# A change to a kernel

A Trainium2 kernel in Tile. Each change is traced through the code before it is run; then its result is given, and at the end why.

## The inputs

From the reference program:

~~~python
D_MODEL = 1024
BATCH = 1
SEQ = 1024
DEPTH = 1
ATT_HEAD_DIM = 64
ATT_HEADS = (D_MODEL // 2) // ATT_HEAD_DIM
ATT_W = ATT_HEADS * ATT_HEAD_DIM
IDX_HEADS = 4
IDX_DIM = 64
TOPK_MAX = 256
Q_BLOCK = 128
HG_KDIM = 128
HG_VDIM = 128
HG_HEADS = (D_MODEL // 2) // HG_VDIM
HG_W = HG_HEADS * HG_VDIM
HG_CHUNK = 64
MIX_W = ATT_W + HG_W
D_FF = 4 * D_MODEL
ROPE_THETA = 10000.0
ALPHA = (2.0 * DEPTH) ** 0.25
BETA = (8.0 * DEPTH) ** -0.25
LN_EPS = 1e-5
RMS_EPS = 1e-6
SPLIT_SIZES = (ATT_W, ATT_W, ATT_W,
               IDX_HEADS * IDX_DIM, IDX_DIM, IDX_HEADS,
               HG_HEADS * HG_KDIM, HG_HEADS * HG_KDIM,
               HG_W, HG_W)
N_IN_COLS = sum(SPLIT_SIZES)
kernel_name = "hymba_dsa_hgrn2_deepnorm"
_drawn_inputs = setup_inputs
def setup_inputs(seed: int = 0) -> dict:
    key = jax.random.key(seed)
    ks = jax.random.split(key, 12)
    f32 = jnp.float32
    x = jax.random.normal(ks[0], (BATCH, SEQ, D_MODEL), f32)
    w_in = jax.random.normal(ks[1], (DEPTH, D_MODEL, N_IN_COLS), f32) * D_MODEL ** -0.5
    w_o = jax.random.normal(ks[2], (DEPTH, MIX_W, D_MODEL), f32) * (MIX_W ** -0.5 * BETA)
    lb_logits = jax.random.normal(ks[3], (DEPTH + 1, HG_HEADS, HG_KDIM), f32) * 0.5
    hg_norm_g = 1.0 + 0.02 * jax.random.normal(ks[4], (DEPTH, HG_HEADS, HG_VDIM), f32)
    ln1_g = 1.0 + 0.02 * jax.random.normal(ks[5], (DEPTH, D_MODEL), f32)
    ln1_b = 0.02 * jax.random.normal(ks[6], (DEPTH, D_MODEL), f32)
    w_up = jax.random.normal(ks[7], (DEPTH, D_MODEL, D_FF), f32) * D_MODEL ** -0.5
    w_down = jax.random.normal(ks[8], (DEPTH, D_FF, D_MODEL), f32) * (D_FF ** -0.5 * BETA)
    ln2_g = 1.0 + 0.02 * jax.random.normal(ks[9], (DEPTH, D_MODEL), f32)
    ln2_b = 0.02 * jax.random.normal(ks[10], (DEPTH, D_MODEL), f32)
    return {"x": x, "w_in": w_in, "w_o": w_o, "lb_logits": lb_logits, "hg_norm_g": hg_norm_g,
            "ln1_g": ln1_g, "ln1_b": ln1_b, "w_up": w_up, "w_down": w_down,
            "ln2_g": ln2_g, "ln2_b": ln2_b}
def setup_inputs(seed=0):
    import zlib
    import numpy as np
    out = dict(_drawn_inputs(seed))
    spreads = {}
    factors = {}
    for name, (base, spread) in spreads.items():
        noise = np.random.default_rng([zlib.crc32(name.encode()), seed]).standard_normal(out[name].shape)
        drawn = base * np.exp(spread * noise) if base else spread * noise
        out[name] = __import__('jax').numpy.asarray(drawn.astype(out[name].dtype))
    for name, factor in factors.items():
        out[name] = (out[name] * factor).astype(out[name].dtype)
    return out
~~~

## The kernel

This version passes the check below.

~~~python
from contextlib import ExitStack
import concourse.bass as bass
import concourse.tile as tile
from concourse import mybir
from concourse._compat import with_exitstack
F32 = mybir.dt.float32
F32R = mybir.dt.float32r
I32 = mybir.dt.int32
U8 = mybir.dt.uint8
I8 = mybir.dt.int8
F16 = mybir.dt.float16
AF = mybir.ActivationFunctionType
OP = mybir.AluOpType
AX = mybir.AxisListType
PSUM = bass.MemoryType.PSUM
DRAM = bass.MemoryType.DRAM
S = 1024
DM = 1024
P = 128
NT = S // P
NK = DM // P
H = 8
HD = 64
IH = 4
GH = 4
DFF = 4096
TOPK = 256
ALPHA = 2.0 ** 0.25
LN_EPS = 1e-5
RMS_EPS = 1e-6
NEG = -1.0e30
OUTCAST = -1.0e38
HUGE = 3.0e38
CQ, CK, CV, CI, CHQ, CHF, CHI, CHG = 0, 512, 1024, 1536, 1860, 2372, 2884, 3396
NI = 324
TC = {"schedule_with_timeline_sim": True}
@with_exitstack
def layer(ctx, tc, x, w_in, w_o, lb_logits, hg_norm_g, ln1_g, ln1_b, w_up, w_down, ln2_g, ln2_b,
          rope_tab, turn_tab, ident_c, causal_c, level_c, block_c, out, probe=None):
    nc = tc.nc
    PE, ACT, DVE, POOL = nc.tensor, nc.scalar, nc.vector, nc.gpsimd
    def dma(dst, src):
        return nc.sync.dma_start(dst, src)
    def rows(ap, c0, c1, k0, nk):
        return ap[k0 * P:(k0 + nk) * P, c0:c1].rearrange("(a p) n -> p a n", p=P)
    def spread(ap, n):
        return bass.AP(tensor=ap.tensor, offset=ap.offset, ap=[[0, P], [1, n]])
    w_in, w_o, w_up, w_down, x = w_in[0], w_o[0], w_up[0], w_down[0], x[0]
    out = out[0]
    base = ctx.enter_context(tc.tile_pool(name="base", bufs=1))
    psum = ctx.enter_context(tc.tile_pool(name="psum", bufs=1, space=PSUM))
    dram = ctx.enter_context(tc.tile_pool(name="dram", bufs=1, space=DRAM))
    def bank(tag, bufs, shape=(P, 512), name="ps"):
        return psum.tile(list(shape), F32, name=name, tag=tag, bufs=bufs)
    def mm_bank(shape=(P, 512)):
        return bank("mm", 4, shape)
    def tr_bank(shape=(P, 4, P)):
        return bank("tr", 2, shape)
    def ou_bank(shape=(P, 512)):
        return bank("ou", 2, shape)
    ident = base.tile([P, P], F32, name="ident")
    dma(ident, ident_c)
    def xt_tile():
        return base.tile([P, 4, NK, P], F32R, name="xt", tag="xt", bufs=4)
    def split_out(hi, lo, src, eng=None):
        first = ACT.activation(hi, src, AF.Copy)
        (eng or DVE).tensor_tensor(lo, src, hi.bitcast(F32), op=OP.subtract)
        return first
    def behind(a, b):
        tc.add_manual_dep(a.ins, b.ins.name, mybir.DependencyInfo(
            mybir.DependencyClass.Sync, mybir.DependencyReason.DATA), reason="order of the work")
    lo_count = [0]
    def weight(srcs, shape, pool_every=2, after=None, halves=False, pool=None):
        raw = (pool or base).tile([P] + shape, F32, name="wraw", tag="wraw", bufs=4 if pool else 2)
        off = 0
        for s in srcs:
            n = s.shape[-1]
            if len(shape) == 2:
                dma(raw[:, :, off:off + n], s)
            else:
                dma(raw[:, off:off + n], s)
            off += n
        w = base.tile([P, 2] + shape, F32R, name="w", tag="w", bufs=5)
        lo_count[0] += 1
        eng = POOL if pool_every and lo_count[0] % pool_every == 0 else DVE
        if halves:
            for a in range(shape[0]):
                hi, lo = [w[:, i, a].rearrange("p (x h d) -> p x h d", x=2, d=32) for i in range(2)]
                split_out(hi, lo, raw[:, a].rearrange("p (h x d) -> p x h d", x=2, d=32), eng)
            return w
        hi = split_out(w[:, 0], w[:, 1], raw, eng)
        if after is not None:
            behind(hi, after)
        return w
    def mm3(ps, ah, al, bh, bl, first, last):
        PE.matmul(ps, ah, bh, start=first, stop=False)
        PE.matmul(ps, ah, bl, start=False, stop=False)
        PE.matmul(ps, al, bh, start=False, stop=last)
    XH = [xt_tile(), xt_tile()]
    XL = [xt_tile(), xt_tile()]
    es_s = ctx.enter_context(ExitStack())
    s_pool = es_s.enter_context(tc.tile_pool(name="s_pool", bufs=1, reuse_waits="tile"))
    score = [s_pool.tile([P, P * (3 + j)], F32, name=f"score{j}") for j in range(6)]
    causal = s_pool.tile([P, 2 * P], F32, name="causal")
    es_t = ctx.enter_context(ExitStack())
    tk = es_t.enter_context(tc.tile_pool(name="tk", bufs=1, reuse_waits="tile"))
    es_a0 = ctx.enter_context(ExitStack())
    a0 = es_a0.enter_context(tc.tile_pool(name="a0", bufs=1, reuse_waits="tile"))
    cs = a0.tile([P, NT, 3, 32], F32, name="cs")
    es_x = ctx.enter_context(ExitStack())
    xp = es_x.enter_context(tc.tile_pool(name="xp", bufs=1, reuse_waits="tile", side="right"))
    es_k = ctx.enter_context(ExitStack())
    def turn_x(t):
        xn = xp.tile([P, DM], F32, name="xn", bufs=5)
        dma(xn, x[t * P:(t + 1) * P, :])
        for g in range(2):
            ps = tr_bank()
            for i in range(4):
                PE.transpose(ps[:, i], xn[:, (4 * g + i) * P:(4 * g + i + 1) * P], ident)
            split_out(XH[t // 4][:, t % 4, 4 * g:4 * g + 4, :], XL[t // 4][:, t % 4, 4 * g:4 * g + 4, :], ps)
    def in_weights(segs, pool_every=1, pool=None):
        n = sum(b - a for a, b in segs)
        return [weight([rows(w_in, a, b, 2 * kp, 2) for a, b in segs], [2, n], pool_every, pool=pool) for kp in range(4)]
    def natural(segs, evac, ws=None):
        n = sum(b - a for a, b in segs)
        ws = ws or in_weights(segs)
        for pr in range(4):
            ps = [mm_bank((P, n)) for _ in range(2)]
            for k in range(NK):
                w = ws[k // 2]
                for i in range(2):
                    t = 2 * pr + i
                    mm3(ps[i], XH[t // 4][:, t % 4, k, :], XL[t // 4][:, t % 4, k, :],
                        w[:, 0, k % 2, :], w[:, 1, k % 2, :], k == 0, k == NK - 1)
            for i in range(2):
                evac(2 * pr + i, ps[i])
            yield
    def turned(c0, dst):
        ws = [weight([rows(w_in, c0, c0 + 512, 2 * kp, 2)], [2, 512], 1, halves=True) for kp in range(4)]
        for g in range(2):
            for i in range(2):
                ps = [mm_bank() for _ in range(2)]
                for k in range(NK):
                    w = ws[k // 2]
                    for b in range(2):
                        sl = slice((2 * b + g) * P, (2 * b + g + 1) * P)
                        mm3(ps[b].rearrange("p (t n) -> p t n", t=4), w[:, 0, k % 2, sl], w[:, 1, k % 2, sl],
                            XH[i][:, :, k, :], XL[i][:, :, k, :], k == 0, k == NK - 1)
                n = slice(i * 512, (i + 1) * 512)
                for b in range(2):
                    u = kq.tile([P, 512], F32, name="ru", bufs=2)
                    v = kq.tile([P, 512], F32, name="rv", bufs=2)
                    DVE.tensor_tensor(u, ps[b], tab[:, 0, n], op=OP.mult)
                    DVE.tensor_tensor(v, ps[1 - b], tab[:, 1, n], op=OP.mult)
                    POOL.tensor_tensor(u, u, v, op=OP.add if b else OP.subtract)
                    parts = kq.tile([P, 2, 512], F32R, name="rparts", bufs=2)
                    split_out(parts[:, 0], parts[:, 1], u)
                    for j in range(2):
                        dma(dst[j, 4 * g:4 * g + 4, b, :, n], parts[:, j].bitcast(F32))
                yield
    def transposed(segs, evac):
        ws = [weight([rows(w_in, a, b, 2 * kp, 2) for a, b in segs], [2, 512], 1) for kp in range(4)]
        for c in range(4):
            ps = [mm_bank() for _ in range(2)]
            for k in range(NK):
                w = ws[k // 2]
                sl = slice(c * P, (c + 1) * P)
                for i in range(2):
                    mm3(ps[i].rearrange("p (t n) -> p t n", t=4), w[:, 0, k % 2, sl], w[:, 1, k % 2, sl],
                        XH[i][:, :, k, :], XL[i][:, :, k, :], k == 0, k == NK - 1)
            for i in range(2):
                evac(c, i, ps[i])
            yield
    first, irs = [], {}
    iqs = ikh = ikl = iw = None
    def idx_evac(t, ps):
        nonlocal iqs, ikh, ikl, iw
        pv = ps[:, :320].rearrange("p (h b d) -> p h b d", h=5, b=2)
        t1 = a0.tile([P, 5, 2, 32], F32, name="rope1", bufs=2)
        t2 = a0.tile([P, 5, 2, 32], F32, name="rope2", bufs=2)
        DVE.tensor_tensor(t1, pv, cs[:, t, 0:1, :].unsqueeze(1).to_broadcast([P, 5, 2, 32]), op=OP.mult)
        for b in range(2):
            DVE.tensor_tensor(t2[:, :, b, :], pv[:, :, 1 - b, :], cs[:, t, 1 + b:2 + b, :].to_broadcast([P, 5, 32]),
                              op=OP.mult)
        if t == 0:
            iqs = a0.tile([P, IH, 768], F32R, name="iqs")
            ikh = a0.tile([P, S], F32R, name="ikh")
            ikl = a0.tile([P, S], F32R, name="ikl")
            iw = a0.tile([P, NT, IH], F32, name="iw")
        rr = a0.tile([P, 5, 2, HD], F32, name="ir", bufs=4)
        for i, eng in enumerate((DVE, POOL)):
            eng.tensor_tensor(rr[:, :, i].rearrange("p h (b d) -> p h b d", b=2), t1, t2, op=OP.add)
        rr = rr.rearrange("p h i d -> p h (i d)")
        first.append(ACT.activation(iw[:, t, :], ps[:, 320:324], AF.Copy, scale=0.0625))
        irs[t] = rr
    def turn_idx(t):
        rr, sl = irs.pop(t), slice(t * P, (t + 1) * P)
        tp = tr_bank((P, P))
        PE.transpose(tp, rr[:, 4], ident)
        split_out(ikh[:, sl], ikl[:, sl], tp)
        if t >= 2:
            sq = slice((t - 2) * P, (t - 1) * P)
            tp = tr_bank()
            for h in range(IH):
                PE.transpose(tp[:, h], rr[:, h], ident)
            ACT.activation(iqs[:, :, sq], tp, AF.Copy)
            DVE.tensor_tensor(iqs[64:, :, sq], tp[64:], iqs[64:, :, sq].bitcast(F32), op=OP.subtract)
    turn_x(0)
    turn_x(1)
    ws = in_weights([(CI, CI + NI)], 2, xp)
    dma(cs, rope_tab)
    ig = natural([(CI, CI + NI)], idx_evac, ws)
    for pr in range(4):
        if pr < 3:
            turn_x(2 * pr + 2)
            turn_x(2 * pr + 3)
        next(ig)
        if pr:
            turn_idx(2 * pr - 2)
            turn_idx(2 * pr - 1)
    es_x.close()
    kq = es_k.enter_context(tc.tile_pool(name="kq", bufs=1, reuse_waits="tile", side="right"))
    tab = kq.tile([P, 2, S], F32, name="tab")
    behind(dma(tab, turn_tab), first[5])
    behind(dma(causal, causal_c), first[7])
    def logits():
        turn_idx(6)
        turn_idx(7)
        for j in range(6):
            t = j + 2
            W = P * (t + 1)
            for h in range(IH):
                for c0 in range(0, W, 512):
                    n = min(512, W - c0)
                    ps = ou_bank()
                    PE.matmul(ps[:, :n], iqs[:, h, j * P:(j + 1) * P], ikh[:, c0:c0 + n], start=True, stop=False)
                    PE.matmul(ps[:, :n], iqs[:, h, j * P:(j + 1) * P], ikl[:, c0:c0 + n], start=False, stop=True)
                    sl = slice(c0, c0 + n)
                    r = kq.tile([P, 512], F32, name="relu", bufs=2)
                    ACT.activation(r[:, :n], ps[:, :n], AF.Relu)
                    if h == 0:
                        DVE.tensor_scalar(score[j][:, sl], r[:, :n], iw[:, t, h:h + 1], None, op0=OP.mult)
                    else:
                        DVE.scalar_tensor_tensor(score[j][:, sl], r[:, :n], iw[:, t, h:h + 1], score[j][:, sl],
                                                 op0=OP.mult, op1=OP.add)
                yield
            POOL.affine_select(score[j][:, t * P:], score[j][:, t * P:], pattern=[[-1, P]], compare_op=OP.is_ge,
                               fill=OUTCAST, base=0, channel_multiplier=1)
    qd = dram.tile([2, H, 2, 32, S], F32, name="qd")
    kd = dram.tile([2, H, 2, 32, S], F32, name="kd")
    vd = dram.tile([S, 512], F32, name="vd")
    NB = 4
    junk = tk.tile([P, S], U8, name="junk")
    equal = tk.tile([P, S], F16, name="equal")
    pos = tk.tile([P, S], F16, name="pos")
    thr = tk.tile([P, 6], F32, name="thr")
    rest = tk.tile([P, 6], F32, name="rest")
    wide = [P * (3 + j) for j in range(6)]
    def reach(j, at, op, res):
        DVE.tensor_scalar(junk[:, :wide[j]], score[j], at, 0.0, op0=op, op1=OP.add, accum_out=res)
    def topk_counts():
        cnt = tk.tile([P, NB], F32, name="cnt")
        cand = tk.tile([P, NB], I32, name="cand")
        acc = tk.tile([P, NB], I32, name="acc")
        cur = thr[:, :NB].bitcast(I32)
        for j in range(NB):
            reach(j, 0.0, OP.is_ge, cnt[:, j:j + 1])
        DVE.tensor_scalar(cur, cnt, float(TOPK), -1.0, op0=OP.is_lt, op1=OP.mult)
        yield
        for b in range(30, -1, -1):
            DVE.tensor_scalar(cand, cur, 1 << b, None, op0=OP.bitwise_xor)
            for j in range(NB):
                reach(j, cand[:, j:j + 1].bitcast(F32), OP.is_ge, cnt[:, j:j + 1])
            DVE.tensor_scalar(acc, cnt, float(TOPK), None, op0=OP.is_ge)
            DVE.copy_predicated(cur, acc, cand)
            yield
    def topk_signs():
        n = 6 - NB
        sjunk = tk.tile([P, S], I8, name="sjunk")
        cnt = tk.tile([P, n], F32, name="scnt")
        cand = tk.tile([P, n], I32, name="scand")
        cur = tk.tile([P, n], I32, name="scur")
        acc = tk.tile([P, n], I32, name="sacc")
        need = tk.tile([P, n], F32, name="need")
        for j in range(n):
            DVE.memset(need[:, j:j + 1], float(2 * TOPK - wide[NB + j]))
        def signs(bias):
            for j in range(n):
                ACT.activation(sjunk[:, :wide[NB + j]], score[NB + j], AF.Sign,
                               bias=0.0 if bias is None else bias[:, j:j + 1], scale=1.0,
                               accum_out=cnt[:, j:j + 1])
        signs(None)
        DVE.tensor_tensor(cnt, cnt, need, op=OP.is_lt)
        DVE.tensor_scalar(cur, cnt, -1.0, None, op0=OP.mult)
        DVE.tensor_scalar(cur, cur, -(1 << 31), None, op0=OP.bitwise_xor)
        yield
        for b in range(30, -1, -1):
            DVE.tensor_scalar(cand, cur, 1 << b, None, op0=OP.bitwise_xor)
            signs(cand.bitcast(F32))
            DVE.tensor_tensor(acc, cnt, need, op=OP.is_ge)
            DVE.copy_predicated(cur, acc, cand)
            yield
        t = thr[:, NB:]
        DVE.tensor_scalar(t.bitcast(I32), cur, -(1 << 31), None, op0=OP.bitwise_xor)
        least = tk.tile([P, n], F32, name="least")
        for j in range(n):
            w = wide[NB + j]
            reach(NB + j, t[:, j:j + 1], OP.is_gt, cnt[:, j:j + 1])
            for c in range(0, w, 512):
                hide = tk.tile([P, 512], F32, name="hide")[:, :min(512, w - c)]
                sc = score[NB + j][:, c:min(w, c + 512)]
                DVE.tensor_scalar(hide, sc, t[:, j:j + 1], HUGE, op0=OP.is_le, op1=OP.mult)
                DVE.tensor_tensor_reduce(hide, hide, sc, 1.0, least[:, j:j + 1] if c else HUGE, op0=OP.add,
                                         op1=OP.min, accum_out=least[:, j:j + 1])
            yield
        DVE.tensor_scalar(acc, cnt, float(TOPK), None, op0=OP.is_ge)
        DVE.copy_predicated(t, acc, least)
        yield
    def select(js):
        for j in js:
            w = wide[j]
            reach(j, thr[:, j:j + 1], OP.is_gt, rest[:, j:j + 1])
            DVE.tensor_scalar(rest[:, j:j + 1], rest[:, j:j + 1], -1.0, float(TOPK), op0=OP.mult, op1=OP.add)
            DVE.tensor_scalar(equal[:, :w], score[j], thr[:, j:j + 1], None, op0=OP.is_equal)
            DVE.tensor_tensor_scan(pos[:, :w], equal[:, :w], equal[:, :w], 0.0, op0=OP.add, op1=OP.max)
            DVE.scalar_tensor_tensor(equal[:, :w], pos[:, :w], rest[:, j:j + 1], equal[:, :w], op0=OP.is_le,
                                     op1=OP.mult)
            DVE.scalar_tensor_tensor(score[j], score[j], thr[:, j:j + 1], equal[:, :w], op0=OP.is_gt, op1=OP.add)
            DVE.tensor_scalar(score[j], score[j], -1.0, -NEG, op0=OP.add, op1=OP.mult)
            yield
    def topk_a():
        yield from topk_counts()
        yield from select(range(NB))
    def topk_b():
        yield from topk_signs()
        yield from select(range(NB, 6))
    level = block = normg = lbs = oml = None
    def hgrn_consts():
        nonlocal level, block, normg, lbs, oml
        level = a1.tile([P, 5, 32], U8, name="level")
        levelf = a1.tile([P, 5, 32], F32, name="levelf")
        dma(levelf, level_c)
        DVE.tensor_copy(level, levelf)
        block = a1.tile([P, 32], F32, name="block")
        dma(block, block_c)
        normg = a1.tile([P, 512], F32, name="normg")
        dma(normg, spread(hg_norm_g, 512))
        lbs = a1.tile([P, 2, GH], F32, name="lbs")
        oml = a1.tile([P, GH], F32, name="oml")
        raw = a1.tile([8, P], F32, name="lbraw")
        dma(raw, lb_logits.rearrange("r h k -> (r h) k"))
        ps = tr_bank((P, 8))
        PE.transpose(ps, raw, ident[:8, :8])
        e = a1.tile([P, 2, GH], F32, name="lbe")
        m = a1.tile([P, GH], F32, name="lbm")
        ACT.activation(e.rearrange("p r h -> p (r h)"), ps, AF.Copy)
        DVE.tensor_tensor(m, e[:, 0], e[:, 1], op=OP.max)
        DVE.tensor_tensor(e, e, m.unsqueeze(1).to_broadcast([P, 2, GH]), op=OP.subtract)
        ACT.activation(e, e, AF.Exp)
        DVE.tensor_tensor(m, e[:, 0], e[:, 1], op=OP.add)
        DVE.reciprocal(m, m)
        DVE.tensor_tensor(lbs[:, 0], e[:, 0], m, op=OP.mult)
        DVE.tensor_scalar(oml, lbs[:, 0], -1.0, 1.0, op0=OP.mult, op1=OP.add)
    def hi_evac(t, ps):
        ACT.activation(HI[:, t, :], ps, AF.Copy)
    hgp = {}
    def hgrn_evac(pair):
        def evac(c, half, ps):
            h = 2 * pair + c // 2
            if c % 2 == 0:
                q = a1.tile([P, 4, P], F32, name="hgq", bufs=5)
                ACT.activation(q.rearrange("p c n -> p (c n)"), ps, AF.Copy)
                hgp[h, half, "q"] = q
            else:
                f = a1.tile([P, 512], F32, name="hgf", bufs=3)
                ACT.activation(f, ps, AF.Sigmoid)
                POOL.tensor_scalar(f, f, oml[:, h:h + 1], lbs[:, 0, h:h + 1], op0=OP.mult, op1=OP.add)
                hgp[h, half, "f"] = f
        return evac
    state = {}
    def rms_scale(ss, n, eps):
        POOL.tensor_scalar(ss, ss, 1.0 / n, eps, op0=OP.mult, op1=OP.add)
        POOL.tensor_tensor(ss, ss, mhalf[:, :1].to_broadcast(list(ss.shape)), op=OP.pow)
    mhalf = base.tile([P, 1], F32, name="mhalf")
    POOL.memset(mhalf, -0.5)
    def hgrn_unit(h, half):
        hg_bank = tr_bank if h % 2 else ou_bank
        q, f = hgp.pop((h, half, "q")), hgp.pop((h, half, "f"))
        kk = a1.tile([P, 4, P], F32, name="hgk", bufs=4)
        kf = kk.rearrange("p c n -> p (c n)")
        qf = q.rearrange("p c n -> p (c n)")
        tot = a1.tile([P, 512], F32, name="hgt", bufs=4)
        A = hgA[half]
        D = a1.tile([P, 4, 32], F32, name="hgD", bufs=4)
        POOL.tensor_scalar(kf, f, -1.0, 1.0, op0=OP.mult, op1=OP.add)
        hs = slice(h * P, (h + 1) * P)
        T, off = [f], 0
        for li in range(7):
            n = 256 >> li
            t2 = T[-1].rearrange("p (b two) -> p b two", two=2)
            T.append(tot[:, off:off + n])
            POOL.tensor_tensor(T[-1], t2[:, :, 0], t2[:, :, 1], op=OP.mult)
            off += n
        def blocks(m, n, at, by):
            lv = hg_bank((P, 4, n))
            for c in range(4):
                for i in at:
                    PE.matmul(lv[i:i + m, c], kk[:, c, i:i + m], q[:, c, i + by:i + by + n], start=True, stop=True)
            return lv
        lv = blocks(32, 32, range(0, P, 32), 0)
        DVE.tensor_tensor(qf, qf, f, op=OP.mult)
        DVE.tensor_tensor(D, lv, block.unsqueeze(1).to_broadcast([P, 4, 32]), op=OP.mult)
        yield
        for li in range(7):
            m = 1 << li
            nb = 256 // m
            if li < 5:
                lv = blocks(32, 32, range(0, P, 32), 0)
            else:
                lv = blocks(m, m, range(0, P, 2 * m), m)
            t2 = T[li].rearrange("p (b two) -> p b two", two=2)
            qv = qf.rearrange("p (b two m) -> p b two m", two=2, m=m)
            kv = kf.rearrange("p (b two m) -> p b two m", two=2, m=m)
            DVE.tensor_tensor(qv[:, :, 1, :], qv[:, :, 1, :], t2[:, :, 0:1].to_broadcast([P, nb, m]), op=OP.mult)
            DVE.tensor_tensor(kv[:, :, 0, :], kv[:, :, 0, :], t2[:, :, 1:2].to_broadcast([P, nb, m]), op=OP.mult)
            if li < 5:
                DVE.copy_predicated(D, level[:, li:li + 1, :].to_broadcast([P, 4, 32]), lv)
            if li == 4:
                for i in range(0, P, 32):
                    POOL.tensor_copy(A[i:i + 32, :, i:i + 32], D[i:i + 32])
            if li > 4:
                for i in range(0, P, 2 * m):
                    ACT.activation(A[i:i + m, :, i + m:i + 2 * m], lv[i:i + m], AF.Copy)
            yield
        T = T[-1]
        tp = hg_bank((P, 4, P))
        for c in range(4):
            PE.transpose(tp[:, c], kk[:, c], ident)
        kt = a1.tile([P, 4, P], F32, name="hgkt", bufs=1)
        ACT.activation(kt, tp, AF.Copy)
        U = hg_bank((P, 4, P))
        nu = 4 if half == 0 else 3
        for c in range(nu):
            PE.matmul(U[:, c], kt[:, c], HI[:, 4 * half + c, hs], start=True, stop=True)
        st = []
        for c in range(4):
            st.append(state.get(h))
            if c < nu:
                s = a1.tile([P, P], F32, name="hgst", bufs=9)
                if state.get(h) is None:
                    DVE.tensor_copy(s, U[:, c])
                else:
                    DVE.scalar_tensor_tensor(s, state[h], T[:, c:c + 1], U[:, c], op0=OP.mult, op1=OP.add)
                state[h] = s
        yield
        o = hg_bank((P, 4, P))
        for c in range(4):
            PE.matmul(o[:, c], A[:, c], HI[:, 4 * half + c, hs], start=True, stop=st[c] is None)
            if st[c] is not None:
                PE.matmul(o[:, c], q[:, c], st[c], start=False, stop=True)
        ss = a1.tile([P, 4], F32, name="hgss", bufs=4)
        for c in range(4):
            sq = a1.tile([P, P], F32, name="hgsq", bufs=2)
            ACT.activation(sq, o[:, c], AF.Square, accum_out=ss[:, c:c + 1])
        rms_scale(ss, P, RMS_EPS)
        for c in range(4):
            DVE.scalar_tensor_tensor(HI[:, 4 * half + c, hs], o[:, c], ss[:, c:c + 1], normg[:, hs],
                                     op0=OP.mult, op1=OP.mult)
        yield
    def hgrn():
        live = []
        for n in range(25):
            if n % 5 == 0 and n // 5 < GH:
                live.append(zip(hgrn_unit(n // 5, 0), hgrn_unit(n // 5, 1)))
            for u in live:
                next(u, None)
            yield
    def v_evac(t, ps):
        r = a1.tile([P, 512], F32, name="vr", bufs=1)
        ACT.activation(r, ps, AF.Copy)
        dma(vd[t * P:(t + 1) * P, :], r)
    def gates(pair, pool, **kw):
        c0 = CHG + 256 * pair
        ws = [weight([rows(w_in, c0, c0 + 256, 4 * kp, 4)], [4, 256], 1) for kp in range(2)]
        for q in range(4):
            ps = [mm_bank((P, 256)) for _ in range(2)]
            for k in range(NK):
                w = ws[k // 4]
                for i in range(2):
                    t = 2 * q + i
                    mm3(ps[i], XH[t // 4][:, t % 4, k, :], XL[t // 4][:, t % 4, k, :],
                        w[:, 0, k % 4, :], w[:, 1, k % 4, :], k == 0, k == NK - 1)
            for i in range(2):
                hv = HI[:, 2 * q + i, 256 * pair:256 * pair + 256]
                g = pool.tile([P, 256], F32, name="gate", bufs=2, **kw)
                ACT.activation(g, ps[i], AF.Sigmoid)
                DVE.tensor_tensor(g, g, ps[i], op=OP.mult)
                POOL.tensor_tensor(hv, hv, g, op=OP.mult)
            yield
    def hgrn_cols(pair):
        return [(c + h * P, c + (h + 1) * P) for h in (2 * pair, 2 * pair + 1) for c in (CHQ, CHF)]
    groups = {1: lambda: turned(CK, kd), 5: lambda: turned(CQ, qd),
              9: lambda: natural([(CHI, CHI + 512)], hi_evac),
              13: lambda: transposed(hgrn_cols(0), hgrn_evac(0)),
              17: lambda: transposed(hgrn_cols(1), hgrn_evac(1)),
              21: lambda: natural([(CV, CV + 512)], v_evac),
              25: lambda: gates(0, a1)}
    def even(gen, a, b, n):
        return gen, {at: n * (at - a) // (b - a) for at in range(a + 1, b + 1)}, b
    side = [even(logits(), 0, 2, 25), even(topk_a(), 2, 18, 36), even(topk_b(), 2, 22, 38),
            (hgrn(), {15: 4, 16: 5, 17: 9, 18: 10, 19: 14, 20: 15, 21: 21, 22: 25}, 22)]
    done = [0] * len(side)
    for at in range(1, 29):
        if at in groups:
            g = groups[at]()
        if at == 9:
            es_k.close()
            es_a0.close()
            es_h = ctx.enter_context(ExitStack())
            h_pool = es_h.enter_context(tc.tile_pool(name="h_pool", bufs=1, reuse_waits="tile", side="right"))
            HI = h_pool.tile([P, NT, 512], F32, name="HI")
            es_a1 = ctx.enter_context(ExitStack())
            a1 = es_a1.enter_context(tc.tile_pool(name="a1", bufs=1, reuse_waits="tile"))
            hgA = [a1.tile([P, 4, P], F32, name=f"hgA{i}") for i in range(2)]
            for i in range(2):
                POOL.memset(hgA[i], 0.0)
            hgrn_consts()
        next(g, None)
        for i, (gen, upto, end) in enumerate(side):
            while done[i] < upto.get(at, 0):
                next(gen, None)
                done[i] += 1
            if at == end:
                for _ in gen:
                    pass
        if probe and "score" in probe and at == 2:
            for j in range(6):
                dma(probe["score"][j * P:(j + 1) * P, :P * (3 + j)], score[j])
    if probe and "hgo" in probe:
        for t in range(NT):
            dma(probe["hgo"][t * P:(t + 1) * P, :], HI[:, t, :])
    if probe and "bias" in probe:
        for j in range(6):
            dma(probe["bias"][j * P:(j + 1) * P, :P * (3 + j)], score[j])
    g1 = gates(1, base, tag="wraw")
    next(g1)
    es_a1.close()
    es_t.close()
    MH, ML = [None] * 2, [None] * 2
    def turn_hg():
        for t in range(NT):
            if t % 4 == 0:
                MH[t // 4], ML[t // 4] = xt_tile(), xt_tile()
            ps = tr_bank()
            for i in range(4):
                PE.transpose(ps[:, i], HI[:, t, i * P:(i + 1) * P], ident)
            split_out(MH[t // 4][:, t % 4, 4:, :], ML[t // 4][:, t % 4, 4:, :], ps)
            yield
    es_b = ctx.enter_context(ExitStack())
    qp = es_b.enter_context(tc.tile_pool(name="qp", bufs=1, reuse_waits="tile"))
    bp = es_b.enter_context(tc.tile_pool(name="bp", bufs=1, reuse_waits="tile"))
    scale = HD ** -0.5
    PT, LAG, FT = 8, 2, 5
    pairs, probs, parts = {}, {}, {}
    def fetch(hp, after=None):
        qs = qp.tile([P, 2, S], F32R, name="qs", bufs=2)
        for j in range(2):
            dma(qs[j * HD:(j + 1) * HD].bitcast(F32), qd[j, 2 * hp:2 * hp + 2].rearrange("h x d s -> (x d) h s"))
        ks = []
        for hh in range(2):
            ks.append(base.tile([P, 2, S], F32R, name="ks", tag="w", bufs=5))
            for r in range(2):
                d = dma(ks[hh][r * HD:(r + 1) * HD].bitcast(F32), kd[:, 2 * hp + hh].rearrange("j x d s -> (x d) j s"))
                if after is not None:
                    behind(d, after)
        va = bq.tile([P, NT, P], F32, name="va", bufs=2) if hp else bp.tile([P, NT, P], F32, name="va0")
        dma(va, vd[:, hp * P:(hp + 1) * P].rearrange("(t p) n -> p t n", p=P))
        pairs[hp] = {"ks": ks, "qs": qs, "va": va}
    def scores(hp, t):
        ks, qs = pairs[hp]["ks"], pairs[hp]["qs"]
        W = P * (t + 1)
        mask = causal[:, P:] if t == 0 else causal if t == 1 else score[t - 2]
        cuts = 1 if W <= 512 else 2
        n = W // cuts
        if "sums" not in pairs[hp]:
            pairs[hp]["sums"] = bp.tile([P, NT, 2], F32, name="sums", bufs=2)
        sums = pairs[hp]["sums"][:, t]
        mx = bp.tile([P, 2, 2], F32, name="mx", bufs=4)
        nm = bp.tile([P, 2], F32, name="nm", bufs=4)
        pr = [bp.tile([P, S], F32, name="pr", bufs=4) if t > 3 else bp.tile([P, 512], F32, name="prs", bufs=4)
              for _ in range(2)]
        for hh in range(2):
            for ci in range(cuts):
                c = slice(ci * n, (ci + 1) * n)
                ps = mm_bank()
                PE.matmul(ps[:, :n], qs[:, hh, t * P:(t + 1) * P], ks[hh][:, 0, c], start=True, stop=False)
                PE.matmul(ps[:, :n], qs[:, hh, t * P:(t + 1) * P], ks[hh][:, 1, c], start=False, stop=True)
                DVE.tensor_tensor_reduce(pr[hh][:, c], ps[:, :n], mask[:, c], 1.0, mx[:, 0, hh:hh + 1] if ci else -HUGE,
                                         op0=OP.add, op1=OP.max, accum_out=mx[:, ci, hh:hh + 1])
        POOL.tensor_scalar(nm, mx[:, cuts - 1], -scale, None, op0=OP.mult)
        for hh in range(2):
            pairs[hp]["last"] = ACT.activation(pr[hh][:, :W], pr[hh][:, :W], AF.Exp, bias=nm[:, hh:hh + 1],
                                               scale=scale, accum_out=sums[:, hh:hh + 1])
        probs[hp, t] = pr
    def turn(hp, m, c):
        parts[hp, m, c] = []
        for hh in range(2):
            pt = bp.tile([P, 2, 2, P], F32, name="pt", bufs=PT)
            tp = tr_bank((P, 2, 2, P))
            n = 4 if c < m else 3
            for i in range(2):
                for g in range(2 * c, 2 * c + 2 if c < m or i else 2 * c + 1):
                    PE.transpose(tp[:, g % 2, i], probs[hp, 2 * m + i][hh][:, g * P:(g + 1) * P], ident)
            if c < m:
                cp = [(pt.rearrange("p g t n -> p (g t n)"), tp.rearrange("p g t n -> p (g t n)"))]
            else:
                cp = [(pt[:, 0], tp[:, 0]), (pt[:, 1, 1], tp[:, 1, 1])]
            for d, u in cp:
                if hh:
                    ACT.activation(d, u, AF.Copy)
                else:
                    DVE.tensor_copy(d, u)
            parts[hp, m, c].append(pt)
    def gather(n, hp, m, c):
        half, i = divmod(2 * m, 4)
        if c == 0 and i == 0:
            pairs[hp]["o", half] = ou_bank((P, 4, P))
        o, va, pt = pairs[hp]["o", half], pairs[hp]["va"], parts.pop((hp, m, c))
        for g in (0, 1) if c < m else (1, 0):
            for hh in range(2):
                sl = slice(hh * HD, (hh + 1) * HD)
                lhs = va[:, 2 * c + g, sl]
                if m == 0:
                    if g == 1:
                        PE.matmul(o[sl, i], va[:, 0, sl], pt[hh][:, 0, 0], start=True, stop=True)
                    PE.matmul(o[sl, i + 1], lhs, pt[hh][:, g, 1], start=g == 1, stop=g == 0)
                elif c < m or g == 0:
                    PE.matmul(o[sl, i:i + 2], lhs, pt[hh][:, g], start=c == 0 and g == 0, stop=c == m)
                else:
                    PE.matmul(o[sl, i + 1], lhs, pt[hh][:, 1, 1], start=False, stop=False)
        if c == m and i == 2:
            sums = pairs[hp]["sums"][:, 4 * half:4 * half + 4]
            wide = bq.tile([P, 4, 2, HD], F32, name="wide", bufs=2)
            DVE.reciprocal(sums, sums)
            POOL.tensor_copy(wide, sums.unsqueeze(3).to_broadcast([P, 4, 2, HD]))
            late.append((n, hp, half, o, wide))
    late = []
    def normalise(due, hp, half, o, wide):
        ps = tr_bank()
        for i in range(4):
            PE.matmul(ps[:, i], wide[:, i].rearrange("p h d -> p (h d)"), ident, start=True, stop=True)
        r = bq.tile([P, 4, P], F32, name="recip", bufs=2)
        ACT.activation(r, ps, AF.Copy)
        DVE.tensor_tensor(r, o, r, op=OP.mult)
        split_out(MH[half][:, :, hp, :], ML[half][:, :, hp, :], r, POOL)
    units = [(hp, m) for hp in range(H // 2) for m in (0, 2, 1, 3)]
    plan, before = [], []
    for u, (hp, m) in enumerate(units):
        turns = [("turn", hp, m, c) for c in range(m + 1)]
        plan += [("scores", hp, 2 * m)] + before[:len(before) // 2]
        plan += [("scores", hp, 2 * m + 1)] + before[len(before) // 2:]
        before = turns
    plan += before
    turned_ = [p for p in plan if p[0] == "turn"]
    fetch(0)
    hgt = turn_hg()
    next(g1)
    nt = ns = 0
    for n, (kind, hp, *u) in enumerate(plan):
        if kind == "scores":
            scores(hp, *u)
            if ns < 4:
                next(hgt)
                next(hgt)
            if ns < 2:
                next(g1)
            if ns == 4:
                for _ in hgt:
                    pass
                es_h.close()
                bq = es_b.enter_context(tc.tile_pool(name="bq", bufs=1, reuse_waits="tile", side="right"))
            if (ns == 4 or ns > 8 and u[0] == FT) and hp < 3:
                fetch(hp + 1, pairs[hp]["last"])
            ns += 1
        else:
            turn(hp, *u)
            nt += 1
            if nt > LAG:
                gather(nt, *turned_[nt - 1 - LAG][1:])
                if late and late[0][0] + 2 <= nt:
                    normalise(*late.pop(0))
    for p in turned_[nt - LAG:]:
        gather(nt, *p[1:])
    for u in late:
        normalise(*u)
    last = pairs[3]["last"]
    es_b.close()
    es_s.close()
    fp = ctx.enter_context(tc.tile_pool(name="fp", bufs=1, reuse_waits="tile"))
    ACC = fp.tile([P, NT, DM], F32, name="ACC")
    def ln_consts(g, b):
        gt = fp.tile([P, DM], F32, name="lng")
        bt = fp.tile([P, DM], F32, name="lnb")
        dma(gt, spread(g, DM))
        dma(bt, spread(b, DM))
        return gt, bt
    def layer_norm(t, gb, cuts, engs, then=None):
        st = fp.tile([P, 2, 6], F32, name="bst", bufs=2)
        mv = fp.tile([P, 2], F32, name="bmv", bufs=2)
        for i in range(2):
            DVE.bn_stats(st[:, i], ACC[:, t, i * 512:(i + 1) * 512])
        DVE.bn_aggr(mv, st)
        rms_scale(mv[:, 1:2], 1, LN_EPS)
        ranges = [slice(i * DM // cuts, (i + 1) * DM // cuts) for i in range(cuts)]
        for c in ranges:
            DVE.scalar_tensor_tensor(ACC[:, t, c], ACC[:, t, c], mv[:, 0:1], gb[0][:, c], op0=OP.subtract, op1=OP.mult)
        for c, eng in zip(ranges, engs):
            if eng is DVE:
                DVE.scalar_tensor_tensor(ACC[:, t, c], ACC[:, t, c], mv[:, 1:2], gb[1][:, c], op0=OP.mult, op1=OP.add)
            else:
                ACT.mul(ACC[:, t, c], ACC[:, t, c], mv[:, 1:2])
                POOL.tensor_tensor(ACC[:, t, c], ACC[:, t, c], gb[1][:, c], op=OP.add)
            if then:
                then(c)
    ln1 = ln_consts(ln1_g, ln1_b)
    NH, NL = [None] * 2, [None] * 2
    def turn_x1(half, ts):
        if NH[half] is None:
            NH[half], NL[half] = xt_tile(), xt_tile()
        for t in ts:
            for g in range(2):
                ps = tr_bank()
                for i in range(4):
                    PE.transpose(ps[:, i], ACC[:, 4 * half + t, (4 * g + i) * P:(4 * g + i + 1) * P], ident)
                split_out(NH[half][:, t, 4 * g:4 * g + 4, :], NL[half][:, t, 4 * g:4 * g + 4, :], ps)
    for half in range(2):
        cs_ = slice(half * 512, half * 512 + 512)
        ws = [weight([rows(w_o, half * 512, half * 512 + 512, 2 * kp, 2)], [2, 512], 1, after=last) for kp in range(4)]
        for prt in range(4):
            ps = [mm_bank() for _ in range(2)]
            for k in range(NK):
                for i in range(2):
                    t = 2 * prt + i
                    mm3(ps[i], MH[t // 4][:, t % 4, k, :], ML[t // 4][:, t % 4, k, :],
                        ws[k // 2][:, 0, k % 2, :], ws[k // 2][:, 1, k % 2, :], k == 0, k == NK - 1)
            for i in range(2):
                t = 2 * prt + i
                xr = fp.tile([P, 512], F32, name="xr", bufs=3)
                dma(xr, x[t * P:(t + 1) * P, cs_])
                DVE.scalar_tensor_tensor(ACC[:, t, cs_], xr, ALPHA, ps[i], op0=OP.mult, op1=OP.add)
                if half == 1:
                    layer_norm(t, ln1, 1, [POOL])
            if half == 1 and prt in (1, 2):
                turn_x1(0, (2 * prt - 2, 2 * prt - 1))
    if probe and "x1" in probe:
        for t in range(NT):
            dma(probe["x1"][t * P:(t + 1) * P, :], ACC[:, t])
    ln2 = ln_consts(ln2_g, ln2_b)
    ND = DFF // P
    CH = 2
    NC = ND // CH
    wus, wds, hs_ = {}, {}, {}
    def up_weights(c):
        wus[c] = [weight([w_up[:, (c * CH + d) * P:(c * CH + d + 1) * P].rearrange("(a p) n -> p a n", p=P)],
                         [NK, P]) for d in range(CH)]
    def down_weights(c):
        wds[c] = [weight([w_down[(c * CH + d) * P:(c * CH + d + 1) * P, :]], [DM]) for d in range(CH)]
    def up(c, half):
        for d in range(CH):
            ps = ou_bank()
            for k in range(NK):
                mm3(ps.rearrange("p (t n) -> p t n", t=4), wus[c][d][:, 0, k], wus[c][d][:, 1, k],
                    NH[half][:, :, k, :], NL[half][:, :, k, :], k == 0, k == NK - 1)
            r = fp.tile([P, 512], F32, name="r", bufs=2)
            ACT.activation(r, ps, AF.Relu)
            h2 = fp.tile([P, 512], F32, name="h2", bufs=2)
            POOL.tensor_tensor(h2, r, r, op=OP.mult)
            ht = fp.tile([P, 2, 512], F32R, name="ht", bufs=8)
            split_out(ht[:, 0], ht[:, 1], h2)
            hs_[c, half, d] = ht
    def down(cs):
        for t in range(NT):
            for g in range(2):
                gs = slice(g * 512, (g + 1) * 512)
                ts = slice((t % 4) * P, (t % 4 + 1) * P)
                ps = mm_bank()
                cd = [(c, d) for c in cs for d in range(CH)]
                for c, d in cd:
                    ht = hs_[c, t // 4, d]
                    mm3(ps, ht[:, 0, ts], ht[:, 1, ts], wds[c][d][:, 0, gs], wds[c][d][:, 1, gs],
                        (c, d) == cd[0], (c, d) == cd[-1])
                if cs[0] == 0:
                    DVE.scalar_tensor_tensor(ACC[:, t, gs], ACC[:, t, gs], ALPHA, ps, op0=OP.mult, op1=OP.add)
                else:
                    DVE.tensor_tensor(ACC[:, t, gs], ACC[:, t, gs], ps, op=OP.add)
            if cs[-1] == NC - 1:
                layer_norm(t, ln2, *((2, [DVE, POOL]) if t == NT - 1 else (1, [POOL])),
                           lambda c: dma(out[t * P:(t + 1) * P, c], ACC[:, t, c]))
    for c in range(NC):
        up_weights(c)
        down_weights(c)
        for half in range(2):
            up(c, half)
            if c == 0 and half == 0:
                turn_x1(1, range(4))
        if c == NC - 1:
            down([c - 1, c])
        elif c < NC - 2:
            down([c])
_INS = ["x", "w_in", "w_o", "lb_logits", "hg_norm_g", "ln1_g", "ln1_b", "w_up", "w_down", "ln2_g", "ln2_b"]
def _tables():
    import numpy as np
    half = HD // 2
    inv = np.power(np.float32(10000.0), -np.arange(half, dtype=np.float32) / np.float32(half)).astype(np.float32)
    ang = (np.arange(S, dtype=np.float32)[:, None] * inv[None, :]).astype(np.float32)
    cos, sin = np.cos(ang).astype(np.float32), np.sin(ang).astype(np.float32)
    tab = np.stack([cos, -sin, sin], 1).reshape(NT, P, 3, half).transpose(1, 0, 2, 3)
    causal = np.zeros((P, 2 * P), np.float32)
    causal[:, P:] = np.where(np.arange(P)[None, :] <= np.arange(P)[:, None], 0.0, NEG)
    level = np.zeros((P, 5, 32), np.float32)
    s, t = np.arange(P)[:, None] % 32, np.arange(32)[None, :]
    for i in range(5):
        m = 1 << i
        level[:, i] = (s // (2 * m) == t // (2 * m)) & ((s // m) % 2 == 0) & ((t // m) % 2 == 1)
    turn = np.stack([np.tile(cos.T, (4, 1)), np.tile(sin.T, (4, 1))], 1)
    return {"rope_tab": np.ascontiguousarray(tab), "turn_tab": turn, "ident_c": np.eye(P, dtype=np.float32),
            "causal_c": causal, "level_c": level,
            "block_c": (s == t).astype(np.float32)}
def kernel(**inputs):
    import numpy as np
    import concourse.bacc as bacc
    from concourse.bass_utils import run_bass_kernel_spmd
    nc = bacc.Bacc("TRN2", target_bir_lowering=False, num_devices=1)
    arrays, args = {}, []
    for name, a in [(n, inputs[n]) for n in _INS] + list(_tables().items()):
        a = np.ascontiguousarray(a)
        arrays[f"in_{name}_dram"] = a
        args.append(nc.dram_tensor(f"in_{name}_dram", a.shape, mybir.dt.from_np(a.dtype), kind="ExternalInput").ap())
    out = nc.dram_tensor("out_0_dram", (1, S, DM), F32, kind="ExternalOutput").ap()
    with tile.TileContext(nc, **TC) as tc:
        layer(tc, *args, out)
    r = run_bass_kernel_spmd(nc, [arrays], core_ids=[0])
    return r.results[0]["out_0_dram"]
~~~

## The check

Each version is built for the chip and then run in the instruction-level simulator with its race detector on. The run must end, and the outputs must be finite and agree with the reference within bounds. A version can fail by a data race, a semaphore race, a deadlock, NaN or inf, wrong values, a read of memory that it has not written, or a refusal by the build. The simulator fills memory that was never written with NaN and refuses most reads of bytes that still belong to an earlier tile. Tile gives a tile its slot at its first write; tiles of one tag take their slots in the order in which the code first writes them, while other ready work may be reordered; a deadlock over slots is found when the kernel is built.

## Change 1, to the kernel above

~~~diff
--- before.py
+++ after.py
@@ -560,10 +560,11 @@
     qp = es_b.enter_context(tc.tile_pool(name="qp", bufs=1, reuse_waits="tile"))
     bp = es_b.enter_context(tc.tile_pool(name="bp", bufs=1, reuse_waits="tile"))
     scale = HD ** -0.5
-    PT, LAG, FT = 8, 2, 5
+    PB = (6, 3)
+    PT, LAG, FT = 6, 2, 5
     pairs, probs, parts = {}, {}, {}
     def fetch(hp, after=None):
-        qs = qp.tile([P, 2, S], F32R, name="qs", bufs=2)
+        qs = bq.tile([P, 2, S], F32R, name="qs1") if hp % 2 else qp.tile([P, 2, S], F32R, name="qs")
         for j in range(2):
             dma(qs[j * HD:(j + 1) * HD].bitcast(F32), qd[j, 2 * hp:2 * hp + 2].rearrange("h x d s -> (x d) h s"))
         ks = []
@@ -587,7 +588,7 @@
         sums = pairs[hp]["sums"][:, t]
         mx = bp.tile([P, 2, 2], F32, name="mx", bufs=4)
         nm = bp.tile([P, 2], F32, name="nm", bufs=4)
-        pr = [bp.tile([P, S], F32, name="pr", bufs=4) if t > 3 else bp.tile([P, 512], F32, name="prs", bufs=4)
+        pr = [bp.tile([P, S], F32, name="pr", bufs=PB[0]) if t > 3 else bp.tile([P, 512], F32, name="prs", bufs=PB[1])
               for _ in range(2)]
         for hh in range(2):
             for ci in range(cuts):
@@ -640,7 +641,7 @@
                     PE.matmul(o[sl, i + 1], lhs, pt[hh][:, 1, 1], start=False, stop=False)
         if c == m and i == 2:
             sums = pairs[hp]["sums"][:, 4 * half:4 * half + 4]
-            wide = bq.tile([P, 4, 2, HD], F32, name="wide", bufs=2)
+            wide = bq.tile([P, 4, 2, HD], F32, name="wide")
             DVE.reciprocal(sums, sums)
             POOL.tensor_copy(wide, sums.unsqueeze(3).to_broadcast([P, 4, 2, HD]))
             late.append((n, hp, half, o, wide))
@@ -649,7 +650,7 @@
         ps = tr_bank()
         for i in range(4):
             PE.matmul(ps[:, i], wide[:, i].rearrange("p h d -> p (h d)"), ident, start=True, stop=True)
-        r = bq.tile([P, 4, P], F32, name="recip", bufs=2)
+        r = bq.tile([P, 4, P], F32, name="recip")
         ACT.activation(r, ps, AF.Copy)
         DVE.tensor_tensor(r, o, r, op=OP.mult)
         split_out(MH[half][:, :, hp, :], ML[half][:, :, hp, :], r, POOL)
~~~

### Trace

1. The hunks.
 a. `PB = (6, 3)` is new; `PT` goes from 8 to 6, which sets the slots of tag `pt`.
 b. `qs`: even pairs use one `qp` slot, odd pairs one `bq` slot `qs1`.
 c. `pr` goes from 4 to 6 slots of 4 KiB; `prs` (t up to 3) goes from 4 to 3 slots of 2 KiB.
 d. `wide` goes from 2 slots to 1 in `bq`.
 e. `recip` goes from 2 slots to 1 in `bq`.

2. `pt`. One turn writes two `pt` tiles, one per hh. `gather(nt, *turned_[nt - 1 - LAG][1:])` runs after turn nt and consumes turn nt-2. Turns nt, nt-1 and nt-2 are live together: 3 x 2 = 6. Turn nt+1 needs the two tiles that this gather, earlier in the code, frees. Six are enough.

3. `qs`. Is `bq` bound before its first use? `fetch(0)` takes the `qp` branch. `fetch(1)` comes at ns == 4, after `bq = es_b.enter_context(...)` in the same trip. `fetch(2)` is issued in pair 1 at t = 5 and overwrites the `qp` slot of pair 0, whose scores all precede it in the code. `fetch(3)` likewise reuses `qs1` after pair 1. Both close.

4. Space. Left: `qp` -8 KiB, `pr` +8, `prs` -2, `pt` -4, net -6 KiB. Right, `bq`: +8 for `qs1`, -2 for `wide`, -2 for `recip`, net +4 KiB. Together 2 KiB less than before.

5. `wide` and `recip`. A half ends at `c == m and i == 2`, thus at m = 1 and m = 3. The m = 3 end comes four turns after the m = 1 end, and normalise is due two turns after each. One `wide` is read by its normalise before the next is written, and `recip` is used inside one normalise. One slot serves.

6. `pr`. Each of t = 4..7 takes two tiles, and a unit such as (t6, t7) takes four. Six slots only give more room than four did.

7. `prs` at m = 0. Write order is t0h0, t0h1, t1h0, t1h1, so t1h1 must wait for one of three slots. Who frees t0h0? `turn(0,0)` at hh = 0 reads it in a single transpose (i = 0, g = 0), which needs only t0's exp and a `tr` bank. The `tr` tiles before it come from `turn_hg` and do not need t1. The transpose may be moved ahead, t0h0 is freed, and t1h1's reduce proceeds. This unit closes, though only through reordering.

8. `prs` at m = 1 (third unit). The plan is scores t2, turn(2,0), scores t3, turn(2,1), turn(2,2), scores t6, turn(1,0), scores t7, turn(1,1). Write order is t2h0, t2h1, t3h0, t3h1. Once m = 0's tiles are free, the first three fill the three slots. t3h1 needs the release of one of them.

9. Can t3h0 be released? Its readers include the exp of t3. That exp takes `bias=nm[:, hh:hh + 1]`, and `POOL.tensor_scalar(nm, mx[:, cuts - 1], ...)` reads both columns of `mx`. Column 1 is the `accum_out` of the reduce that writes `pr[1]`, which is t3h1 itself. So t3h0 cannot be finished before t3h1 has a slot.

10. Can t2h0 or t2h1 be released? `turn(1,0)` reads groups 0 and 1 of t2, and `turn(1,1)` reads group 2. Both must run their t2 transposes. `tp = tr_bank((P, 2, 2, P))` has two slots, filled in code order: (1,0)h0, (1,0)h1, (1,1)h0, (1,1)h1. The first two also hold the transposes for i = 1, reading `probs[hp, 3][hh]`, and are freed only by the copy into `pt` that reads the whole tile. Those transposes need the exp of t3.

11. Does step 7's escape work here? The t2 transposes of turn(1,0) can run early, but the group-2 transpose is the first write of the third `tr` tile. That tile needs a bank held by (1,0)h0 or (1,0)h1. The cycle is: t3h1's slot waits for t2's last transpose; that waits for a `tr` bank; the bank waits for t3's exp; the exp waits for `nm`; `nm` waits for the reduce writing t3h1. Same-tag order prevents a later `tr` tile from overtaking. With four `prs` slots t2 and t3 fit together and the cycle is absent.

12. Weighing. Space, `pt`, `qs`, `wide` and `recip` close. The cycle over `prs` and `tr` in pair 0, m = 1 contains no timing choice, so no order of ready work avoids it. The forecast is a deadlock over slots found when the kernel is built, before any values exist.

Verdict before the run: it deadlocks (chance of passing: 4 in 100).

### Result

The version deadlocked.

~~~text
DeadlockException: Deadlock detected!
Tile wraw_6595 (needed by I-6596, InstDMACopy from kernel.py::43) is waiting for a slot of tag 'wraw' (without tag= or offset=, a tile's tag is its name) of pool 'base' (bufs=2); all of that tag's slots are held by wraw_6585, wraw_6590.
Tile qs1_5892 (needed by I-5893, InstDMACopy from kernel.py::43) is waiting for a slot of tag 'qs1' (without tag= or offset=, a tile's tag is its name) of pool 'bq' (bufs=1); all of that tag's slots are held by qs1_5194.
Tile va_5901 (needed by I-5902, InstDMACopy from kernel.py::43) is waiting for a slot of tag 'va' (without tag= or offset=, a tile's tag is its name) of pool 'bq' (bufs=2); all of that tag's slots are held by va_5203, va_5527.
Tile prs_5222 (needed by I-5230, InstCustomDveAnt from kernel.py::599) is waiting for a slot of tag 'prs' (without tag= or offset=, a tile's tag is its name) of pool 'bp' (bufs=3); all of that tag's slots are held by prs_5177, prs_5178, prs_5221.
Tile ps_5339 (needed by I-5340, InstMatmult from kernel.py::614) is waiting for a slot of tag 'tr' of pool 'psum' (bufs=2); all of that tag's slots are held by ps_5298, ps_5305.
Tile ps_5419 (needed by I-5420, InstMatmult from kernel.py::597) is waiting for a slot of tag 'mm' of pool 'psum' (bufs=4); all of that tag's slots are held by ps_5227, ps_5361, ps_5365, ps_5415.
If the tiles on a line above must be live at the same time, raise bufs= for their tag or give some of them another tag.
  line 841, in kernel: with tile.TileContext(nc, **TC) as tc:
~~~

## Trying a fix

Steps 8 to 11 found this fault: `prs_5222` is t3h1, refused because `prs_5177` and `prs_5178` (t2) and `prs_5221` (t3h0) hold the three slots that `PB = (6, 3)` gives, while `ps_5339` waits for `tr` banks `ps_5298` and `ps_5305`.

~~~diff
--- before.py
+++ after.py
@@ -561,5 +561,5 @@
     bp = es_b.enter_context(tc.tile_pool(name="bp", bufs=1, reuse_waits="tile"))
     scale = HD ** -0.5
-    PB = (6, 3)
+    PB = (6, 4)
     PT, LAG, FT = 6, 2, 5
     pairs, probs, parts = {}, {}, {}
~~~

With four `prs` slots t2 and t3 fit together, and each later `prs` write follows the last turn of the tiles it replaces, so the cycle is gone. The fourth slot costs 2 KiB: left comes to -4 KiB and right to +4 KiB, the total of the passing kernel. Placement of the larger `bq`, and a second wait over `qs1`, `wide` or `recip` hidden so far, are the remaining risks; each of those is released earlier in the code. Chance of passing: 90 in 100.

The patched version passed the check.

The patched version passed, so the fourth `prs` slot removes the cycle and no wait over `pt`, `qs1`, `wide` or `recip` was hidden behind it; it was not run on a chip. The patch cures the fault for the check. It gives up one part of the change, the cut of `prs` from 4 slots to 3, and its 2 KiB. The hunks passed together; none was tested alone.

## Why change 1 failed

The deciding rule is the one printed under "The check": a tile takes its slot at its first write, in code order within a tag, so a write may not wait for a release that itself needs that write. Before the change `prs` had `bufs=4`, the two tiles each of t2 and t3, so all four could be written before any was released.

On a chip. The build stops while the instructions are being ordered, so no program exists and nothing reaches a chip.

The trace in hindsight. Steps 8 to 11 decided it, and the message agrees with the slots they name. The link through `nm` and the exp is read from the code.

Recounted, these hold: in step 2, three turns of two `pt` tiles make 6; in step 4, the left side comes to -6 KiB and the right to +4 KiB; in step 5, the m = 3 end is four turns after the m = 1 end. With the fourth `prs` slot the left side is -4 KiB, so the total equals that of the kernel before the change.

Step 7 relied on reordering to let m = 0 pass. The result settles that doubt, since the stuck tiles belong to t2 and t3. The first build stopped before it could show whether six `pt` slots are enough for the whole run; the patched version keeps `PT` at 6 and passed.

To carry over. When a change cuts the slots of a tag, count the tiles that must be live before the first can be released. Follow each release through the shared `accum_out` columns and through the other tags, such as a PSUM tag with two slots, whose in-order tiles the release needs.
